# Entry to the S5 scan set-up on the vector engine, after the first layer norm of each layer

A Trainium2 kernel in raw Bass, reviewed for correctness before it was run.

## The reference

~~~python
import math
import jax
import jax.numpy as jnp
from jax import lax
import numpy as np
D_MODEL = 1024
BATCH = 1
SEQ = 512
DEPTH = 2
N_META = 16
BLOCK_Q = 128
MIX_WIDTH = D_MODEL // 2
V_HEAD_DIM = 64
MLA_HEADS = MIX_WIDTH // V_HEAD_DIM
QK_NOPE_DIM = 64
QK_ROPE_DIM = 32
QK_HEAD_DIM = QK_NOPE_DIM + QK_ROPE_DIM
Q_LORA_RANK = 3 * D_MODEL // 8
KV_LORA_RANK = D_MODEL // 4
ROPE_BASE = 10000.0
CONV_WIDTH = MIX_WIDTH
CONV_K = 3
S5_WIDTH = MIX_WIDTH
S5_GROUP = 16
S5_GROUPS = S5_WIDTH // S5_GROUP
S5_STATE = 64
N_BRANCH = 3
D_FF = 128 * ((8 * D_MODEL // 3 + 127) // 128)
ALPHA = (2.0 * DEPTH) ** 0.25
BETA = (8.0 * DEPTH) ** -0.25
LN_EPS = 1e-5
RMS_EPS = 1e-6
IN_SPLITS = (Q_LORA_RANK, KV_LORA_RANK, QK_ROPE_DIM, CONV_WIDTH, CONV_WIDTH, CONV_WIDTH, S5_WIDTH, N_BRANCH * D_MODEL)
D_IN = sum(IN_SPLITS)
kernel_name = "hybrid_mla_shortconv_s5_deepnorm_macaron"
def layer_norm(x, g, b):
    xf = x.astype(jnp.float32)
    mu = jnp.mean(xf, axis=-1, keepdims=True)
    var = jnp.mean(jnp.square(xf - mu), axis=-1, keepdims=True)
    y = (xf - mu) * lax.rsqrt(var + LN_EPS) * g.astype(jnp.float32) + b.astype(jnp.float32)
    return y.astype(x.dtype)
def rms_norm(x, g):
    xf = x.astype(jnp.float32)
    y = xf * lax.rsqrt(jnp.mean(jnp.square(xf), axis=-1, keepdims=True) + RMS_EPS) * g.astype(jnp.float32)
    return y.astype(x.dtype)
def swiglu(x, w_gate, w_up, w_down):
    return (jax.nn.silu(x @ w_gate) * (x @ w_up)) @ w_down
def rope(x, pos):
    d = x.shape[-1]
    inv_freq = ROPE_BASE ** (-jnp.arange(0, d, 2, dtype=jnp.float32) / d)
    ang = pos.astype(jnp.float32)[:, None] * inv_freq[None, :]
    cos = jnp.cos(ang)[None, :, None, :]
    sin = jnp.sin(ang)[None, :, None, :]
    xf = x.astype(jnp.float32)
    x1, x2 = xf[..., : d // 2], xf[..., d // 2:]
    return jnp.concatenate([x1 * cos - x2 * sin, x2 * cos + x1 * sin], axis=-1).astype(x.dtype)
def mla_branch(c_q_raw, c_kv_raw, k_rope_raw, q_norm_g, w_uq, kv_norm_g, w_ukv, w_out):
    B, L, _ = c_q_raw.shape
    pos = jnp.arange(L)
    q = (rms_norm(c_q_raw, q_norm_g) @ w_uq).reshape(B, L, MLA_HEADS, QK_HEAD_DIM)
    kv = (rms_norm(c_kv_raw, kv_norm_g) @ w_ukv).reshape(B, L, MLA_HEADS, QK_NOPE_DIM + V_HEAD_DIM)
    q = jnp.concatenate([q[..., :QK_NOPE_DIM], rope(q[..., QK_NOPE_DIM:], pos)], axis=-1)
    k_rope = rope(k_rope_raw[:, :, None, :], pos)
    k = jnp.concatenate([kv[..., :QK_NOPE_DIM], jnp.broadcast_to(k_rope, (B, L, MLA_HEADS, QK_ROPE_DIM))], axis=-1)
    v = kv[..., QK_NOPE_DIM:]
    pad = (-L) % BLOCK_Q
    padw = ((0, 0), (pad, 0), (0, 0), (0, 0))
    q, k, v = jnp.pad(q, padw), jnp.pad(k, padw), jnp.pad(v, padw)
    n_blocks = (L + pad) // BLOCK_Q
    scale = QK_HEAD_DIM ** -0.5
    outs = []
    for i in range(n_blocks):
        kend = (i + 1) * BLOCK_Q
        qs = q[:, i * BLOCK_Q: kend]
        s = jnp.einsum('bqhd,bkhd->bhqk', qs, k[:, :kend]).astype(jnp.float32) * scale
        qi = i * BLOCK_Q + jnp.arange(BLOCK_Q)
        ki = jnp.arange(kend)
        mask = (ki[None, :] <= qi[:, None]) & (ki[None, :] >= pad)
        s = jnp.where(mask[None, None], s, -1e30)
        p = jax.nn.softmax(s, axis=-1).astype(v.dtype)
        outs.append(jnp.einsum('bhqk,bkhd->bqhd', p, v[:, :kend]))
    o = jnp.concatenate(outs, axis=1)[:, pad:]
    return o.reshape(B, L, MLA_HEADS * V_HEAD_DIM) @ w_out
def short_conv_branch(xbar, b_gate, c_gate, conv_w, conv_b, w_out):
    L = xbar.shape[1]
    u = c_gate * xbar
    up = jnp.pad(u, ((0, 0), (CONV_K - 1, 0), (0, 0)))
    y = conv_b + sum(conv_w[j] * up[:, j: j + L] for j in range(CONV_K))
    return (b_gate * y) @ w_out
def _ssm_combine(e1, e2):
    a1r, a1i, b1r, b1i = e1
    a2r, a2i, b2r, b2i = e2
    ar = a2r * a1r - a2i * a1i
    ai = a2r * a1i + a2i * a1r
    br = a2r * b1r - a2i * b1i + b2r
    bi = a2r * b1i + a2i * b1r + b2i
    return (ar, ai, br, bi)
def s5_branch(u, a_re, a_im, log_dt, b_re, b_im, c_re, c_im, d, w_glu, b_glu, w_out):
    B, L, _ = u.shape
    f32 = jnp.float32
    uf = u.astype(f32).reshape(B, L, S5_GROUPS, S5_GROUP)
    a_re, a_im = a_re.astype(f32), a_im.astype(f32)
    dt = jnp.exp(log_dt.astype(f32))[:, None]
    mag = jnp.exp(dt * a_re)
    ab_re, ab_im = mag * jnp.cos(dt * a_im), mag * jnp.sin(dt * a_im)
    den = a_re * a_re + a_im * a_im
    nr, ni = ab_re - 1.0, ab_im
    coef_re = (nr * a_re + ni * a_im) / den
    coef_im = (ni * a_re - nr * a_im) / den
    b_re, b_im = b_re.astype(f32), b_im.astype(f32)
    bb_re = coef_re[..., None] * b_re - coef_im[..., None] * b_im
    bb_im = coef_re[..., None] * b_im + coef_im[..., None] * b_re
    bu_re = jnp.einsum('gnh,blgh->blgn', bb_re, uf)
    bu_im = jnp.einsum('gnh,blgh->blgn', bb_im, uf)
    shp = (1, L, S5_GROUPS, S5_STATE)
    elems = (jnp.broadcast_to(ab_re[None, None], shp), jnp.broadcast_to(ab_im[None, None], shp), bu_re, bu_im)
    _, _, xr, xi = lax.associative_scan(_ssm_combine, elems, axis=1)
    y = (jnp.einsum('ghn,blgn->blgh', c_re.astype(f32), xr)
         - jnp.einsum('ghn,blgn->blgh', c_im.astype(f32), xi)
         + d.astype(f32) * uf)
    y = jax.nn.gelu(y.reshape(B, L, S5_WIDTH).astype(u.dtype))
    y = y * jax.nn.sigmoid(y @ w_glu + b_glu)
    return y @ w_out
def hybrid_layer(x, ffn1_w_gate, ffn1_w_up, ffn1_w_down, ln1_g, ln1_b, w_in,
                 mla_q_norm_g, mla_w_uq, mla_kv_norm_g, mla_w_ukv, mla_w_o,
                 conv_w, conv_b, conv_w_out,
                 s5_a_re, s5_a_im, s5_log_dt, s5_b_re, s5_b_im, s5_c_re, s5_c_im, s5_d, s5_w_glu, s5_b_glu, s5_w_out,
                 w_o, ln2_g, ln2_b, ffn2_w_gate, ffn2_w_up, ffn2_w_down, ln3_g, ln3_b):
    B, L, _ = x.shape
    x = layer_norm(ALPHA * x + 0.5 * swiglu(x, ffn1_w_gate, ffn1_w_up, ffn1_w_down), ln1_g, ln1_b)
    proj = x @ w_in
    c_q, c_kv, k_rope, xbar, b_gate, c_gate, u_s5, gates = jnp.split(proj, np.cumsum(IN_SPLITS)[:-1].tolist(), axis=-1)
    y_a = mla_branch(c_q, c_kv, k_rope, mla_q_norm_g, mla_w_uq, mla_kv_norm_g, mla_w_ukv, mla_w_o)
    y_b = short_conv_branch(xbar, b_gate, c_gate, conv_w, conv_b, conv_w_out)
    y_c = s5_branch(u_s5, s5_a_re, s5_a_im, s5_log_dt, s5_b_re, s5_b_im, s5_c_re, s5_c_im, s5_d, s5_w_glu, s5_b_glu, s5_w_out)
    g = jax.nn.sigmoid(gates.reshape(B, L, N_BRANCH, D_MODEL))
    mixed = g[:, :, 0] * y_a + g[:, :, 1] * y_b + g[:, :, 2] * y_c
    x = layer_norm(ALPHA * x + mixed @ w_o, ln2_g, ln2_b)
    x = layer_norm(ALPHA * x + 0.5 * swiglu(x, ffn2_w_gate, ffn2_w_up, ffn2_w_down), ln3_g, ln3_b)
    return x
def setup_inputs(seed: int = 0) -> dict:
    key = jax.random.key(seed)
    keys = iter(jax.random.split(key, 48))
    f32 = jnp.float32
    def nrm(shape, scale):
        return jax.random.normal(next(keys), shape, f32) * scale
    def gain(shape):
        return 1.0 + nrm(shape, 0.01)
    Dp = DEPTH
    n_idx = jnp.arange(S5_STATE, dtype=f32)
    inp = {}
    inp["x"] = nrm((BATCH, SEQ, D_MODEL), 1.0)
    inp["meta"] = nrm((N_META, D_MODEL), 1.0)
    inp["ffn1_w_gate"] = nrm((Dp, D_MODEL, D_FF), D_MODEL ** -0.5)
    inp["ffn1_w_up"] = nrm((Dp, D_MODEL, D_FF), D_MODEL ** -0.5)
    inp["ffn1_w_down"] = nrm((Dp, D_FF, D_MODEL), BETA * D_FF ** -0.5)
    inp["ln1_g"] = gain((Dp, D_MODEL))
    inp["ln1_b"] = nrm((Dp, D_MODEL), 0.01)
    inp["w_in"] = nrm((Dp, D_MODEL, D_IN), D_MODEL ** -0.5)
    inp["mla_q_norm_g"] = gain((Dp, Q_LORA_RANK))
    inp["mla_w_uq"] = nrm((Dp, Q_LORA_RANK, MLA_HEADS * QK_HEAD_DIM), Q_LORA_RANK ** -0.5)
    inp["mla_kv_norm_g"] = gain((Dp, KV_LORA_RANK))
    inp["mla_w_ukv"] = nrm((Dp, KV_LORA_RANK, MLA_HEADS * (QK_NOPE_DIM + V_HEAD_DIM)), KV_LORA_RANK ** -0.5)
    inp["mla_w_o"] = nrm((Dp, MLA_HEADS * V_HEAD_DIM, D_MODEL), (MLA_HEADS * V_HEAD_DIM) ** -0.5)
    inp["conv_w"] = nrm((Dp, CONV_K, CONV_WIDTH), CONV_K ** -0.5)
    inp["conv_b"] = nrm((Dp, CONV_WIDTH), 0.01)
    inp["conv_w_out"] = nrm((Dp, CONV_WIDTH, D_MODEL), CONV_WIDTH ** -0.5)
    inp["s5_a_re"] = -0.5 * jnp.exp(nrm((Dp, S5_GROUPS, S5_STATE), 0.01))
    inp["s5_a_im"] = math.pi * n_idx + nrm((Dp, S5_GROUPS, S5_STATE), 0.01)
    inp["s5_log_dt"] = jax.random.uniform(next(keys), (Dp, S5_GROUPS), f32, math.log(1e-3), math.log(1e-1))
    inp["s5_b_re"] = nrm((Dp, S5_GROUPS, S5_STATE, S5_GROUP), (2 * S5_GROUP) ** -0.5)
    inp["s5_b_im"] = nrm((Dp, S5_GROUPS, S5_STATE, S5_GROUP), (2 * S5_GROUP) ** -0.5)
    inp["s5_c_re"] = nrm((Dp, S5_GROUPS, S5_GROUP, S5_STATE), (2 * S5_STATE) ** -0.5)
    inp["s5_c_im"] = nrm((Dp, S5_GROUPS, S5_GROUP, S5_STATE), (2 * S5_STATE) ** -0.5)
    inp["s5_d"] = nrm((Dp, S5_GROUPS, S5_GROUP), 1.0)
    inp["s5_w_glu"] = nrm((Dp, S5_WIDTH, S5_WIDTH), S5_WIDTH ** -0.5)
    inp["s5_b_glu"] = nrm((Dp, S5_WIDTH), 0.01)
    inp["s5_w_out"] = nrm((Dp, S5_WIDTH, D_MODEL), S5_WIDTH ** -0.5)
    inp["w_o"] = nrm((Dp, D_MODEL, D_MODEL), BETA * D_MODEL ** -0.5)
    inp["ln2_g"] = gain((Dp, D_MODEL))
    inp["ln2_b"] = nrm((Dp, D_MODEL), 0.01)
    inp["ffn2_w_gate"] = nrm((Dp, D_MODEL, D_FF), D_MODEL ** -0.5)
    inp["ffn2_w_up"] = nrm((Dp, D_MODEL, D_FF), D_MODEL ** -0.5)
    inp["ffn2_w_down"] = nrm((Dp, D_FF, D_MODEL), BETA * D_FF ** -0.5)
    inp["ln3_g"] = gain((Dp, D_MODEL))
    inp["ln3_b"] = nrm((Dp, D_MODEL), 0.01)
    return inp
def reference(x, meta, ffn1_w_gate, ffn1_w_up, ffn1_w_down, ln1_g, ln1_b, w_in,
              mla_q_norm_g, mla_w_uq, mla_kv_norm_g, mla_w_ukv, mla_w_o,
              conv_w, conv_b, conv_w_out,
              s5_a_re, s5_a_im, s5_log_dt, s5_b_re, s5_b_im, s5_c_re, s5_c_im, s5_d, s5_w_glu, s5_b_glu, s5_w_out,
              w_o, ln2_g, ln2_b, ffn2_w_gate, ffn2_w_up, ffn2_w_down, ln3_g, ln3_b):
    B = x.shape[0]
    h = jnp.concatenate([jnp.broadcast_to(meta[None].astype(x.dtype), (B, N_META, D_MODEL)), x], axis=1)
    for i in range(DEPTH):
        h = hybrid_layer(h, ffn1_w_gate[i], ffn1_w_up[i], ffn1_w_down[i], ln1_g[i], ln1_b[i], w_in[i],
                         mla_q_norm_g[i], mla_w_uq[i], mla_kv_norm_g[i], mla_w_ukv[i], mla_w_o[i],
                         conv_w[i], conv_b[i], conv_w_out[i],
                         s5_a_re[i], s5_a_im[i], s5_log_dt[i], s5_b_re[i], s5_b_im[i], s5_c_re[i], s5_c_im[i],
                         s5_d[i], s5_w_glu[i], s5_b_glu[i], s5_w_out[i],
                         w_o[i], ln2_g[i], ln2_b[i], ffn2_w_gate[i], ffn2_w_up[i], ffn2_w_down[i], ln3_g[i], ln3_b[i])
    return h[:, N_META:]
_drawn_inputs = setup_inputs
def setup_inputs(seed=0):
    import zlib
    import numpy as np
    out = dict(_drawn_inputs(seed))
    spreads = {}
    factors = {'ln1_g': 3.591,
     'ln1_b': 3.65,
     'mla_q_norm_g': 8.0,
     'mla_kv_norm_g': 8.0,
     'conv_b': 24.942,
     's5_a_re': 64.0,
     's5_a_im': 64.0,
     's5_log_dt': 64.0,
     's5_b_re': 64.0,
     's5_b_im': 64.0,
     's5_c_re': 64.0,
     's5_c_im': 64.0,
     's5_b_glu': 200.0,
     'ln2_g': 3.77,
     'ln2_b': 3.752,
     'ln3_g': 3.909,
     'ln3_b': 3.876}
    for name, (base, spread) in spreads.items():
        noise = np.random.default_rng([zlib.crc32(name.encode()), seed]).standard_normal(out[name].shape)
        drawn = base * np.exp(spread * noise) if base else spread * noise
        out[name] = jnp.asarray(drawn.astype(out[name].dtype))
    for name, factor in factors.items():
        out[name] = (out[name] * factor).astype(out[name].dtype)
    return out
~~~

## The kernel before

This version failed with a data race:

~~~text
RaceCondition: Single-core race (core 0)
WRITE(s5_decays_91) without proper synchronization with prior op READ(ln_in_74) which is DVE instruction #367, but this WRITE is only synchronized with DVE instructions through #366.
Prior Instruction I-12363 : DVE TensorTensor wait:S[ln_hi]>=R[DVE_tmp_12360] out=[dt.float32r@x_lo_50_set+3168:[[4224, 128], [1, 528]]] in=[dt.float32@ln_in_74_set+3168:[[4224, 128], [1, 528]], dt.float32@x_hi_49_set+3168:[[4224, 128], [1, 528]]] op=AluOpType.subtract  update:S[x_ready]++1
Current Instruction I-12368 : DVE Memset out=[dt.float32@s5_decays_91_set:[[1056, 128], [66, 16]]] mode=Const constant=0 
~~~

Parts that the change does not touch are left out, as marked.

~~~python
import numpy as np
import concourse.bass as bass
from concourse import mybir
from contextlib import ExitStack
P = 128
D_MODEL, SEQ, DEPTH, N_META = 1024, 512, 2, 16
L = SEQ + N_META
HALF = L // 2
MIX = D_MODEL // 2
HEADS, NOPE, ROPE, VDIM = 8, 64, 32, 64
QKD = NOPE + ROPE
QR, KVR = 3 * D_MODEL // 8, D_MODEL // 4
CONV_K = 3
GROUP, GROUPS, STATE = 16, 32, 64
D_FF = P * ((8 * D_MODEL // 3 + P - 1) // P)
ALPHA = (2.0 * DEPTH) ** 0.25
LN_EPS, RMS_EPS = 1e-5, 1e-6
KD, NF, MT = D_MODEL // P, D_FF // P, MIX // P
TC = 8
NC = L // TC
HC = NC // 2
PAIRS = GROUPS // 2
QT = [(i * P, min(P, L - i * P)) for i in range((L + P - 1) // P)]
NQ = len(QT)
VREG = (NQ - 1) * P
C_CKV = QR
C_KR = QR + KVR
C_XBAR = C_KR + ROPE
C_B = C_XBAR + MIX
C_C = C_B + MIX
C_U = C_C + MIX
C_G = C_U + MIX
KR_AT = 64
SLOTS = 4
RAW = 2
STATES_AT = 8
AHEAD = SLOTS - 1
PARTS = [(0, 8), (8, 8), (16, 6)]
PART_AT = [sum(2 * nf + KD for _, nf in PARTS[:n]) for n in range(len(PARTS))]
FFN_CH = 2 * NF + len(PARTS) * KD
TAKES = 2 * len(PARTS) * KD + KD
# ... lines 42 to 44 left out
B_CONV = B_M1 + N_M1
B_V = B_CONV + 3 * MT
B_GLU = B_V + 2
B_HEAD = B_GLU + MT
B_MERGE = B_HEAD + 4 * HEADS
B_WO = B_MERGE + 4 * KD
B_FFN2 = B_WO + KD
CH = B_FFN2 + FFN_CH
assert CH % SLOTS == 0 and not (B_M1 | B_HEAD | B_MERGE | B_WO | B_FFN2) % SLOTS
FFN_COLS = [c for _, nf in PARTS for c in [8 * P] * (2 * nf) + [nf * P] * KD]
COLS = (FFN_COLS + [8 * P] * (N_M1 + 3 * MT) + [HEADS * VDIM] * 2 + [MT * P] * MT
        + [3 * P, 2 * P, 8 * P, MT * P] * HEADS + [8 * P, MT * P] * (2 * KD) + [8 * P] * KD + FFN_COLS)
assert len(COLS) == CH
SWAPPED = 32 * (HEADS + 1)
CONV_PAIR = [0, 1, 2, 3, 0, 1, 2, 3, 0, 3, 0, 3]
CONV_AFTER = [max([k for k in range(n) if CONV_PAIR[k] == CONV_PAIR[n]], default=None) for n in range(3 * MT)]
ARENA_WORDS = 53100
PC_LN = 0
PC_QG, PC_KG = 48, 51
PC_CW, PC_CB = 53, 65
PC_GB, PC_D = 69, 73
PC_N = 77
TWO_PI_INV = float(np.float32(1 / (2 * np.pi)))
PI_A = 6.28125
PI_B = float(np.float32(np.round((2 * np.pi - PI_A) * 2 ** 20) / 2 ** 20))
PI_C = float(np.float32(2 * np.pi - PI_A - PI_B))
ROUND = 12582912.0
SIN_MAX = 3.1415925
# ... lines 73 to 93 left out
def build(nc, t):
    f32, f32r = mybir.dt.float32, mybir.dt.float32r
    ALU, ACT, AX = mybir.AluOpType, mybir.ActivationFunctionType, mybir.AxisListType
    ds = bass.ds
    ctx = ExitStack()
    with ctx:
        UNIT = L * 4
        base = (nc.sbuf_base + 31) // 32 * 32
        ctx.enter_context(nc.sbuf_tensor("arena", [P, ARENA_WORDS], f32))
# ... lines 103 to 120 left out
        U = lambda k: m0 + k * UNIT
# ... lines 122 to 151 left out
        X = at("s5_state", [P, 2, PAIRS, NC], f32, U(4))
# ... lines 153 to 165 left out
        K = at("s5_toeplitz", [P, MT, TC, P], f32, lfT_at)
# ... lines 167 to 177 left out
        V = at("v", [P, NQ, HEADS * VDIM], f32, U(36))
        PT = at("probs_T", [P, NQ, L], f32, U(41))
# ... lines 180 to 188 left out
        ps = ctx.enter_context(nc.psum_tensor("ps", [P, 8, 512], f32))
        pair = lambda k: ps[:, 2 * k:2 * k + 2, 0:HALF]
        two = lambda ap: ap.rearrange("p (h t) -> p h t", h=2)
        def sem(name):
            return ctx.enter_context(nc.semaphore(name))
        w_loaded = [sem(f"w_loaded{s}") for s in range(RAW)]
        w_rounded, w_split, chunk_done = sem("w_rounded"), sem("w_split"), sem("chunk_done")
        const_in, out_written, x_ready = sem("const_in"), sem("out_written"), sem("x_ready")
        tile_in = [sem(f"tile_in{k}") for k in range(KD)]
        par_in, s5p_in, b_in, c_in = sem("par_in"), sem("s5p_in"), sem("b_in"), sem("c_in")
# ... lines 199 to 240 left out
        def _(sp):
# ... lines 242 to 309 left out
            for k in range(KD):
                sp.wait_ge(x_ready, 3 * KD * DEPTH + k + 1)
                sp.dma_start(t["out"][k * P:(k + 1) * P, :], z[:, k, N_META:L]).then_inc(out_written, 16)
            sp.wait_ge(out_written, 16 * KD)
# ... lines 314 to 343 left out
        def _(pe):
# ... lines 345 to 389 left out
            def ffn(l, b0, w):
                x0 = l * 24 + w * 16
                for part, ((f0, nf), at_) in enumerate(zip(PARTS, PART_AT)):
# ... lines 393 to 396 left out
                    if part == 0:
                        pe.wait_ge(silu_done, n0 + 2)
                        pe.wait_ge(hid_done, n0 + 2)
                        first_products(l, [pair(k) for k in range(3)], bu, xh, xl, x_ready, x0)
                        split_ready(l, bu + 3)
                        product(pair(3), bu + 3, 0, xh, xl, KD, True, True).then_inc(chunk_done, 1)
# ... lines 403 to 451 left out
            def m1(l):
                pe.wait_ge(m1_taken, l * (N_M1 - 1) + 3)
                first_products(l, [pair(k) for k in range(3)], B_M1, xh, xl, x_ready, l * 24 + 8)
                for n in range(3, N_M1):
                    c = B_M1 + n
# ... lines 457 to 695 left out
        def _(act):
# ... lines 697 to 781 left out
            with act.Fori(0, DEPTH) as l:
                st = Steps(act, act_step, l, ACT_STEPS)
                act.wait_ge(x_ready, l * 24 + 8)
                act.dma_start(par[:], t["par"][ds(l, 1)].rearrange("a p c -> (a p) c")).then_inc(par_in, 16)
                act.dma_start(s5p[:, 0:3], t["s5_par"][ds(l, 1)].rearrange("a p k c -> (a p) k c")).then_inc(s5p_in, 16)
# ... lines 787 to 934 left out
        def _(dve):
            tt, ts, stt = nc.vector.tensor_tensor, nc.vector.tensor_scalar, nc.vector.scalar_tensor_tensor
            MUL, ADD, SUB = ALU.mult, ALU.add, ALU.subtract
# ... lines 938 to 943 left out
            def layer_norm(l, which, st, scale, last_chunk):
# ... lines 945 to 947 left out
                    dve.wait_ge(chunk_done, done_at(l, last_chunk(k)))
                    ins = stt(two(z[:, k]), pair(k % 2), scale, two(z[:, k]), MUL, ADD)
                    follow(ins, z_taken, t0 + (k + 3))
                if which == 1:
                    for k in range(KD):
                        ins = tt(z[:, k], xhf[:, k], xlf[:, k], ADD)
                    st.done(ins)
                take(0)
                take(1)
                st.done(tt(stat[:, 1], z[:, 0], z[:, 1], ADD))
                take(2)
                tt(stat[:, 1], stat[:, 1], z[:, 2], ADD).then_inc(ln_sums, 1)
                dve.wait_ge(ln_stat, n * 3 + 1)
                st.done(ts(two(stat[:, 0]), pair(2), 1.0 / (3 * P), None, MUL))
                st.done(tt(z[:, 3], z[:, 3], stat[:, 0], SUB))
                take(3)
                dev = lambda k: tt(z[:, k], z[:, k], stat[:, 0], SUB)
                square_of = lambda k, out: st.done(tt(out, z[:, k], z[:, k], MUL))
                add_sum = lambda k: tt(stat[:, 1], stat[:, 1], z[:, k], ADD)
                for k in (4, 0, 1, 2):
                    dev(k)
                st.done(stt(stat[:, 1], stat[:, 0], -3.0, stat[:, 1], MUL, ADD))
                add_sum(3)
                square_of(0, stat[:, 2])
                for k in range(3, KD - 1):
                    if k > 3:
                        take(k)
                        for j in {4: (5,), 5: (6, 7)}.get(k, ()):
                            dev(j)
                        add_sum(k)
                    dve.wait_ge(ln_square, n * 5 + (k - 2))
                    ins = tt(stat[:, 2], stat[:, 2], stat[:, 3 + k % 2], ADD)
                    if k < KD - 2:
                        st.done(ins)
                    if k in (4, 5):
                        square_of(k - 3, stat[:, 3 + (k + 1) % 2])
                        st.done(tt(stat[:, 2], stat[:, 2], stat[:, 3 + (k + 1) % 2], ADD))
                ins.then_inc(ln_sums, 1)
                take(KD - 1)
                dve.wait_ge(ln_stat, n * 3 + 2)
                st.done(ts(two(stat[:, 0]), pair(2), 1.0 / D_MODEL, None, MUL))
                st.done(tt(stat[:, 3], stat[:, 0], stat[:, 0], MUL))
                dve.wait_ge(ln_stat, n * 3 + 3)
                stt(two(stat[:, 2]), pair(3), 1.0 / D_MODEL, two(stat[:, 3]), MUL, SUB).then_inc(ln_var, 1)
                for k in range(2):
                    dev(k)
                dve.wait_ge(ln_sd, n + 1)
                st.done(nc.vector.reciprocal(stat[:, 1], stat[:, 2]))
                for k in range(KD + 1):
                    if k < KD:
                        tt(z[:, k], z[:, k], stat[:, 1], MUL).then_inc(ln_scaled, 1)
                    if k:
                        dve.wait_ge(ln_hi, n * KD + k)
                        tt(xl[:, k - 1], z[:, k - 1], xhf[:, k - 1], SUB).then_inc(x_ready, 1)
                    if k + 2 < KD:
                        st.done(dev(k + 2))
            def ffn(l, b0, w, st):
                if w == 0:
                    s5_parameters(l, st)
                    dve.wait_ge(b_in, l * 32 + 32)
                for part, ((f0, nf), at_) in enumerate(zip(PARTS, PART_AT)):
                    bu, bd = b0 + at_, b0 + at_ + 2 * nf
                    t0 = takes_at(l, 2 * w, part)
                    for f in range(nf):
                        n0 = (l * 2 + w) * NF + f0 + f
                        dve.wait_ge(silu_done, n0 + 3)
                        dve.wait_ge(chunk_done, done_at(l, bu + 2 * f + 1))
                        st.done(tt(two(glf[:, f]), two(glf[:, f]), pair(2 * (f % 2) + 1), MUL))
                        st.done(ts(gh[:, f], glf[:, f], 1.0, None, MUL))
                        tt(gl[:, f], glf[:, f], ghf[:, f], SUB).then_inc(hid_done, 1)
                        if part == 0:
                            tt(z[:, f], xhf[:, f], xlf[:, f], ADD)
                        if w == 0 and part == 0:
                            in_step(l, f, st)
                        if w == 0 and part == 1 and f < TC - 1:
                            out_step(l, f + 1, st)
                    if part == len(PARTS) - 1:
                        break
                    for d in range(KD):
                        dve.wait_ge(chunk_done, done_at(l, bd + d))
                        ins = stt(two(z[:, d]), pair(d % 2), 0.5 / ALPHA, two(z[:, d]), MUL, ADD)
                        follow(ins, z_taken, t0 + (d + 3))
                        if w == 0 and part == 0:
                            turn_step(l, d, st)
                layer_norm(l, 2 * w, st, 0.5 / ALPHA, lambda k: b0 + PART_AT[-1] + 2 * PARTS[-1][1] + k)
            def s5_parameters(l, st):
                q = lambda k: s5p[:, k]
                dve.wait_ge(dt_done, l + 1)
                tt(q(3), q(2), q(0), MUL)
                st.done(tt(q(4), q(2), q(1), MUL))
                st.done(ts(q(5), q(4), TWO_PI_INV, ROUND, MUL, ADD))
                st.done(ts(q(5), q(5), ROUND, None, SUB))
                for c in (PI_A, PI_B, PI_C):
                    st.done(stt(q(4), q(5), -c, q(4), MUL, ADD))
                ts(q(4), q(4), SIN_MAX, -SIN_MAX, ALU.min, ALU.max).then_inc(trig_in, 1)
                dve.wait_ge(trig_done, l + 1)
                st.done(tt(q(7), q(7), q(7), MUL))
                st.done(ts(q(7), q(7), -2.0, 1.0, MUL, ADD))
                tt(s5lam[:, 0], q(3), q(7), MUL)
                tt(s5lam[:, 1], q(3), q(6), MUL)
                mag, re, im = q(3), q(7), q(6)
                for k in range(3):
                    tt(q(8), re, re, MUL)
                    tt(q(9), im, im, MUL)
                    st.done(tt(q(10), re, im, MUL))
                    re, im, up = turn[:, 0], turn[:, 1], decay[:]
                    tt(up, mag, mag, MUL)
                    tt(re, q(8), q(9), SUB)
                    st.done(ts(im, q(10), 2.0, None, MUL))
                    mag = up
                tt(q(8), re, re, MUL)
                st.done(tt(q(9), im, im, MUL))
                st.done(tt(q(8), q(8), q(9), ADD))
                st.done(ts(q(8), q(8), -0.5, 1.5, MUL, ADD))
                tt(re, re, q(8), MUL)
                st.done(tt(im, im, q(8), MUL))
                tt(q(5), q(0), q(0), MUL)
                st.done(tt(q(8), q(1), q(1), MUL))
                st.done(tt(q(5), q(5), q(8), ADD))
                nc.vector.reciprocal(q(5), q(5))
                st.done(ts(q(8), s5lam[:, 0], -1.0, None, ADD))
                tt(q(3), q(8), q(0), MUL)
                tt(q(4), s5lam[:, 1], q(1), MUL)
                tt(q(6), s5lam[:, 1], q(0), MUL)
                st.done(tt(q(7), q(8), q(1), MUL))
                tt(q(3), q(3), q(4), ADD)
                st.done(tt(q(6), q(6), q(7), SUB))
                tt(s5cf[:, 0], q(3), q(5), MUL)
                tt(s5cf[:, 1], q(6), q(5), MUL)
                st.done(ts(q(11), q(8), 1.0, None, MUL))
            def cmul(st, out, ar, ai, br, bi, n):
                p4 = [tmp[:, k, 0:PAIRS * n].rearrange("p (q h) -> p q h", q=PAIRS) for k in range(4)]
                tt(p4[0], ar, br, MUL)
                tt(p4[1], ai, bi, MUL)
                tt(p4[2], ar, bi, MUL)
                st.done(tt(p4[3], ai, br, MUL))
                flat = len(out[0].shape) == 2
                f = (lambda ap: ap.rearrange("p q h -> p (q h)")) if flat else (lambda ap: ap)
                tt(out[0], f(p4[0]), f(p4[1]), SUB)
                st.done(tt(out[1], f(p4[2]), f(p4[3]), ADD))
            def each(ap, n):
                return ap.unsqueeze(2).to_broadcast([P, PAIRS, n])
            by_pair = lambda ap: ap.rearrange("p (q h) -> p q h", q=PAIRS)
            def in_step(l, j, st):
                own = [by_pair(bcomp[:, n]) for n in range(2)]
                if j == 0:
                    cmul(st, [bcomp[:, 0], bcomp[:, 1]], each(s5cf[:, 0], GROUP), each(s5cf[:, 1], GROUP), own[0],
                         own[1], GROUP)
                br, bi = own if j == 0 else [lfS[:, n, :, :, TC - j] for n in range(2)]
                cmul(st, [lfS[:, n, :, :, TC - 1 - j] for n in range(2)], each(s5lam[:, 0], GROUP),
                     each(s5lam[:, 1], GROUP), br, bi, GROUP)
                if j == TC - 1:
                    dve.sem_inc(lf_ready, 1)
            def turn_step(l, d, st):
                wr, wi = turns
                if d == 0:
                    cmul(st, [bS[:, 0], bS[:, 1]], each(s5cf[:, 0], 32), each(s5cf[:, 1], 32), by_pair(bS[:, 0]),
                         by_pair(bS[:, 1]), 32)
                    dve.memset(wr[:, :, 0:1], 1.0)
                    dve.memset(wi[:, :, 0:1], 0.0)
                    for n in range(2):
                        ins = ts(turns[n][:, :, 1], turn[:, n], 1.0, None, MUL)
                    st.done(ins)
                    return
                k = 2 ** (d - 1)
                w = min(k, NC - 1 - k)
                wk = [v[:, :, k:k + 1].to_broadcast([P, PAIRS, w]) for v in turns]
                cmul(st, [v[:, :, k + 1:k + 1 + w] for v in turns], wk[0], wk[1], wr[:, :, 1:1 + w],
                     wi[:, :, 1:1 + w], w)
            def out_step(l, j, st):
                if j == 1:
                    dve.wait_ge(c_in, l * 16 + 16)
                    dve.wait_ge(lf_turned, l * 8 + 8)
                    st.done(ts(cl[:, 0, 1], cl[:, 0, 1], -1.0, None, MUL))
                lr, li = (s5lam[:, n].unsqueeze(2).to_broadcast([P, PAIRS, 32]) for n in range(2))
                br, bi = (by_pair(cl[:, j - 1, n]) for n in range(2))
                p4 = [tmp[:, k] for k in range(4)]
                for dst, a, b in zip(p4, (lr, li, lr, li), (br, bi, bi, br)):
                    ins = tt(by_pair(dst), a, b, MUL)
                st.done(ins)
                tt(cl[:, j, 0], p4[0], p4[1], ADD)
                st.done(tt(cl[:, j, 1], p4[2], p4[3], SUB))
                if j == TC - 1:
                    dve.sem_inc(cl_ready, 1)
            def conv_tile(l, m, st):
                n0 = 3 * m
                def there(n):
                    dve.wait_ge(chunk_done, done_at(l, B_CONV + n0 + n))
                    return pair(CONV_PAIR[n0 + n])
                def taken(ins, n):
                    follow(ins, conv_taken, l * 3 * MT + (n0 + n + 1))
                taken(ts(two(stat[:, 0]), there(0), 1.0, None, MUL), 0)
                taken(tt(two(conv_u[:, 2:]), two(stat[:, 0]), there(1), MUL), 1)
                tap = lambda j: par[:, PC_CW + 4 * j + m:PC_CW + 4 * j + m + 1]
                st.done(ts(stat[:, 0], conv_u[:, 2:], tap(2), par[:, PC_CB + m:PC_CB + m + 1], MUL, ADD))
                for j in (1, 0):
                    st.done(stt(stat[:, 0], conv_u[:, j:j + L], tap(j), stat[:, 0], MUL, ADD))
                taken(tt(two(zlf[:, m]), two(stat[:, 0]), there(2), MUL), 2)
                split_tile(st, zh[:, m], zl[:, m], zlf[:, m]).then_inc(conv_done, 1)
            def scan_begin(l, st):
                dve.memset(decays[:, :, 0:1], 0.0)
                ts(decays[:, :, 1:NC], decay[:].unsqueeze(2).to_broadcast([P, PAIRS, NC - 1]), 1.0, None, MUL)
                st.done(dve.memset(X[:, :, :, 0:1].rearrange("p r q c -> p (r q) c"), 0.0))
                N = NC - 1
                t2 = [stat[:, n, 0:4 * N].rearrange("p (q c) -> p q c", q=4) for n in range(2)]
                for m in range(MT):
                    dve.wait_ge(f_ready, l * MT + (m + 1))
                    fr, fi = (ps[:, 2 * m + n, 0:4 * NC].rearrange("p (q c) -> p q c", q=4)[:, :, 0:N] for n in range(2))
                    wr, wi = (v[:, 4 * m:4 * m + 4, 1:NC] for v in turns)
                    gr, gi = (X[:, n, 4 * m:4 * m + 4, 1:NC] for n in range(2))
                    tt(gr, fr, wr, MUL)
                    tt(t2[0], fi, wi, MUL)
                    tt(gi, fi, wr, MUL)
                    follow(tt(t2[1], fr, wi, MUL), f_taken, l * MT + (m + 1))
                    tt(gr, gr, t2[0], ADD)
                    ins = tt(gi, gi, t2[1], SUB)
                    st.done(ins)
            def scan(l, st):
                for n in range(2):
                    y = X[:, n].rearrange("p q c -> p (q c)")
                    ins = nc.vector.tensor_tensor_scan(y, decays[:].rearrange("p q c -> p (q c)"), y, 0.0, MUL, ADD)
                st.done(ins)
            def scan_turned_back(l, m, st):
                a, b, c, d = (back[:, n] for n in range(4))
                wr, wi = (v[:, 4 * m:4 * m + 4].rearrange("p q c -> p (q c)") for v in turns)
                yr, yi = (X[:, n, 4 * m:4 * m + 4].rearrange("p q c -> p (q c)") for n in range(2))
                tt(a, yr, wr, MUL)
                tt(b, yi, wi, MUL)
                tt(c, yr, wi, MUL)
                st.done(tt(d, yi, wr, MUL))
                tt(yr, a, b, SUB)
                ins = tt(yi, c, d, ADD)
                if m < MT - 1:
                    st.done(ins)
                else:
                    follow(ins, scan_done, l + 1)
                    dve.memset(K[:], 0.0).then_inc(k_zero, 1)
            def latent_sums(l, st):
                for n, (src, k1, m0_) in enumerate(((cqf, 3, MT), (kvf, 2, MT + 3))):
                    for k in range(k1):
                        dve.wait_ge(m1_taken, l * (N_M1 - 1) + (m0_ + k + 5))
                        dst = stat[:, 3 + n] if k == 0 else stat[:, 0]
                        ins = tt(dst, src[:, k], src[:, k], MUL)
                        if k:
                            st.done(ins)
                            ins = tt(stat[:, 3 + n], stat[:, 3 + n], stat[:, 0], ADD)
                        if k < k1 - 1:
                            st.done(ins)
                    ins.then_inc(rms_sums, 1)
                dve.wait_ge(chunk_done, done_at(l, B_M1 + N_M1 - 1))
                src = pair((N_M1 - 1) % 4)
                tt(two(kr[64:96]), src[64:96], two(rope_cos[64:96]), MUL)
                follow(tt(two(stat[64:96, 2]), src[96:128], two(rope_sin[96:128]), MUL), kr_taken, l + 1)
                tt(kr[64:96], kr[64:96], stat[64:96, 2], ADD).then_inc(kr_done, 1)
                dve.wait_ge(rms_stat, l * 2 + 2)
                for n, width in enumerate((QR, KVR)):
                    ins = ts(two(stat[:, 3 + n]), pair(2 + n), 1.0 / width, RMS_EPS, MUL, ADD)
                ins.then_inc(rms_taken, 1)
            def latents_begin(l, st):
                for v in (kvh, kvl):
                    dve.memset(v[:, 2 * L:2 * L + P].bitcast(f32), 0.0)
                dve.wait_ge(rms_sd, l + 1)
                for n in range(2):
                    ins = nc.vector.reciprocal(stat[:, 3 + n], stat[:, 3 + n])
                st.done(ins)
            def latent_tiles(l, n, st):
                src, hi, lo, k1, col = ((cqf, cqh, cql, 3, PC_QG), (kvf, kvh3, kvl3, 2, PC_KG))[n]
                for k in range(k1):
                    g = par[:, col + k:col + k + 1]
                    st.done(tt(src[:, k], src[:, k], stat[:, 3 + n], MUL))
                    st.done(ts(hi[:, k], src[:, k], g, None, MUL))
                    stt(lo[:, k], src[:, k], g, hi[:, k].bitcast(f32), MUL, SUB).then_inc(lat_ready, 1)
            def s5_outputs(l, st):
                for m in range(MT):
                    dve.wait_ge(y_ready, l * MT + (m + 1))
                    half = lambda ap: ap.rearrange("p (h s) c -> p h s c", h=2)
                    stt(half(ug[:, :, m]), half(ug[:, :, m]), par[:, PC_D + m:PC_D + m + 1],
                        ps[:, 2 * (m % 2):2 * (m % 2) + 2, 0:HALF].rearrange("p h (s c) -> p h s c", s=TC // 2),
                        MUL, ADD).then_inc(y_taken, 1)
                tok = lambda ap: ap.rearrange("p (c s) -> p c s", s=TC)
                for m in range(MT):
                    dve.wait_ge(gelu_done, l * MT + (m + 1))
                    gelu = ug[:, :, m].rearrange("p s c -> p c s")
                    st.done(ts(tok(yh[:, m]), gelu, 1.0, None, MUL))
                    tt(tok(yl[:, m]), gelu, tok(yhf[:, m]), SUB).then_inc(y_split, 1)
                for m in range(MT):
                    dve.wait_ge(glu_sig, l * MT + (m + 1))
                    gelu = ug[:, :, m].rearrange("p s c -> p c s")
                    tt(tok(slf[:, m]), gelu, tok(stat[:, 2 + m % 2]), MUL).then_inc(glu_out, 1)
            def heads(l, st):
                scale = QKD ** -0.5
                at_head = lambda i, b: l * HEADS + i * 2 + b
                def rope_q(i, b):
                    dve.wait_ge(chunk_done, done_at(l, B_HEAD + 4 * b) + i * 8)
                    src = pair(3 - b)
                    tt(two(qT[64:96, b]), src[64:96], two(rope_cos[64:96]), MUL)
                    follow(tt(two(stat[64:96, 1 + b]), src[96:128], two(rope_sin[96:128]), MUL),
                           q_turned, at_head(i, b) + 1)
                    tt(qT[64:96, b], qT[64:96, b], stat[64:96, 1 + b], ADD).then_inc(q_ready, 1)
                def row_max(i, b, j):
                    q0, nq = QT[j]
                    col = NQ * b + j
                    dve.wait_ge(s_done, at_head(i, b) * NQ + (j + 1))
                    if nq == P:
                        diag, row, ax = ps[:, j % 2, q0:q0 + P], ps[:, j % 2, 0:q0 + P], AX.X
                    else:
                        diag, row, ax = ps[0:nq, 1, q0 - HALF:L - HALF], pair(0)[0:nq], AX.XY
                    st.done(tt(diag, diag, mask[0:nq, 0:nq], ADD))
                    st.done(nc.vector.tensor_reduce(small[0:nq, 0, col:col + 1], row, ax, ALU.max))
                    ts(small[0:nq, 1, col:col + 1], small[0:nq, 0, col:col + 1], -scale, None,
                       MUL).then_inc(nb_ready, 1)
                def normalise(i, b, j):
                    q0, nq = QT[j]
                    col, buf = NQ * b + j, (NQ * b + j) % 2
                    dve.wait_ge(p_exp, at_head(i, b) * NQ + (j + 1))
                    st.done(nc.vector.reciprocal(small[0:nq, 3, col:col + 1], small[0:nq, 2, col:col + 1]))
                    n = q0 + nq
                    ts(pr[0:nq, buf, 0:n], pr[0:nq, buf, 0:n], small[0:nq, 3, col:col + 1], None,
                       MUL).then_inc(p_ready, 1)
                def take_branch(i, b):
                    dve.wait_ge(conv_sig, at_head(i, b) + 1)
                    dve.wait_ge(chunk_done, done_at(l, B_HEAD + 4 * b + 3) + i * 8)
                    dst = mlf[:, ds(i * 2 + b, 1)].rearrange("p a (h t) -> p (a h) t", h=2)
                    stt(dst, two(stat[:, 0]), 1.0, pair(3 - b), ADD, MUL).then_inc(conv_mul, 1)
                def head(i, b, i_next, last=False):
                    row_max(i, b, 0)
                    row_max(i, b, 1)
                    normalise(i, b, 0)
                    normalise(i, b, 1)
                    row_max(i, b, 2)
                    row_max(i, b, 3)
                    normalise(i, b, 2)
                    normalise(i, b, 3)
                    row_max(i, b, 4)
                    take_branch(i, b)
                    normalise(i, b, 4)
                    if not last:
                        rope_q(i_next, 1 - b)
                rope_q(0, 0)
                with loop(dve, 0, HEADS // 2 - 1) as i:
                    st.enter(i, 30)
                    head(i, 0, i)
                    head(i, 1, i + 1)
                    st.leave(HEADS // 2 - 1)
                head(HEADS // 2 - 1, 0, HEADS // 2 - 1)
                head(HEADS // 2 - 1, 1, 0, last=True)
            def split_branches(l, st):
                for m in range(MT):
                    st.done(ts(sh[:, m], slf[:, m], 1.0, None, MUL))
                    tt(sl[:, m], slf[:, m], shf[:, m], SUB).then_inc(s_split, 1)
                dve.wait_ge(o_done, l * HEADS + HEADS)
                for m in range(MT):
                    st.done(ts(oh[:, m], olf[:, m], 1.0, None, MUL))
                    tt(ol[:, m], olf[:, m], ohf[:, m], SUB).then_inc(o_split, 1)
            def merge(l, st):
                with loop(dve, 0, KD // 2) as i:
                    st.enter(i, 6)
                    for b in range(2):
                        k = ds(i * 2 + b, 1)
                        flat = lambda ap: ap[:, k].rearrange("p a t -> p (a t)")
                        for r in range(2):
                            n = 2 * b + r
                            dve.wait_ge(gate_sig, l * 2 * KD + i * 4 + (n + 3))
                            dve.wait_ge(chunk_done, done_at(l, B_MERGE + 2 * n + 1) + i * 8)
                            ins = stt(two(stat[:, 2]), two(stat[:, n % 2]), 1.0, pair(2 * (n % 2) + 1), ADD, MUL)
                            follow(ins, merge_mul, l * 2 * KD + i * 4 + (n + 3))
                            st.done(tt(flat(mlf), flat(mlf), stat[:, 2], ADD))
                        st.done(ts(flat(mh), flat(mlf), 1.0, None, MUL))
                        tt(flat(ml), flat(mlf), flat(mhf), SUB).then_inc(mix_done, 1)
                    st.leave(KD // 2)
            dve.sem_inc(hid_done, 2)
            dve.sem_inc(z_taken, 2)
            dve.sem_inc(merge_mul, 2)
            dve.memset(eps_col[:], LN_EPS / ALPHA ** 2)
            dve.memset(ones[:], 1.0).then_inc(ones_set, 1)
            for k in range(KD):
                dve.wait_ge(tile_in[k], 16)
                ts(xh[:, k], z[:, k], 1.0, None, MUL).then_inc(first_hi, 1)
                dve.wait_ge(first_hi, k + 1)
                tt(xl[:, k], z[:, k], xhf[:, k], SUB).then_inc(x_ready, 1)
            dve.wait_ge(const_in, 16 * 5)
            with loop(dve, 0, DEPTH) as l:
                st = Steps(dve, dve_step, l, DVE_STEPS)
                ffn(l, B_FFN1, 0, st)
                scan_begin(l, st)
                latent_sums(l, st)
                scan(l, st)
                st.done(dve.memset(conv_u[:, 0:2], 0.0))
                scan_turned_back(l, 0, st)
                scan_turned_back(l, 1, st)
                conv_tile(l, 0, st)
                scan_turned_back(l, 2, st)
                scan_turned_back(l, 3, st)
                conv_tile(l, 1, st)
                latents_begin(l, st)
                latent_tiles(l, 0, st)
                conv_tile(l, 2, st)
                latent_tiles(l, 1, st)
                conv_tile(l, 3, st)
                s5_outputs(l, st)
                heads(l, st)
# ... lines 1349 to 1353 left out
ACT_STEPS, DVE_STEPS = 27, 429
_WEIGHTS = ("ffn1_w_gate", "ffn1_w_up", "ffn1_w_down", "w_in", "mla_w_uq", "mla_w_ukv", "mla_w_o", "conv_w_out",
# ... lines 1356 to 1392 left out
def kernel(**inputs):
# ... lines 1394 to 1397 left out
    t = {n: nc.dram_tensor(f"in_{n}", a.shape, mybir.dt.from_np(a.dtype), kind="ExternalInput").ap()
         for n, a in arrays.items()}
    t["out"] = nc.dram_tensor("out_T", (D_MODEL, SEQ), mybir.dt.float32, kind="ExternalOutput").ap()
# ... lines 1401 to 1404 left out
~~~

## The change

The decay table and the chunk states of the S5 scan lie in arena memory that earlier phases also use; the decay table shares bytes with the layer-norm buffer `z`. The change makes `scan_begin` wait until the layer norm has finished its last split of `z` into `xh` and `xl`, counted by `x_ready`. After that wait the vector engine may clear and fill `decays` and clear the first column of `X`.

~~~diff
--- before.py
+++ after.py
@@ -1144,8 +1144,9 @@
                     st.done(stt(stat[:, 0], conv_u[:, j:j + L], tap(j), stat[:, 0], MUL, ADD))
                 taken(tt(two(zlf[:, m]), two(stat[:, 0]), there(2), MUL), 2)
                 split_tile(st, zh[:, m], zl[:, m], zlf[:, m]).then_inc(conv_done, 1)
             def scan_begin(l, st):
+                dve.wait_ge(x_ready, l * 24 + 16)
                 dve.memset(decays[:, :, 0:1], 0.0)
                 ts(decays[:, :, 1:NC], decay[:].unsqueeze(2).to_broadcast([P, PAIRS, NC - 1]), 1.0, None, MUL)
                 st.done(dve.memset(X[:, :, :, 0:1].rearrange("p r q c -> p (r q) c"), 0.0))
                 N = NC - 1
~~~

## The check

The check is the build for the chip, then a run in the instruction-level simulator with its race detector on. The run must end, and the outputs must be finite and agree with the reference within bounds. The ways it can end:

A. it passes
B. a data race: two accesses to the same memory (SBUF, PSUM or DRAM) that nothing orders, a PSUM bank conflict among them
C. a semaphore race: a wait that different increments can meet, or an increment or clear that is not ordered with a wait and can change what the wait sees
D. deadlock or hang: instructions wait on each other for ever, whether the build finds the cycle, the simulator stops, or the run times out
E. NaN or inf turns up in an output or on the way
F. wrong values: finite, but they differ from the reference by more than the check allows
G. a read of memory that was never written or still holds another tile's data, or an access out of bounds
H. the build refuses the kernel: no space, an operand or instruction that the hardware rules do not allow, or a check of the builder such as low-precision accumulation
I. the chip stops the program with an error

## The review, before the run

**The reported pair.** The prior read is `tt(xl[:, k - 1], z[:, k - 1], xhf[:, k - 1], SUB)`. Its offset of 3168 elements is 6 × 528, so it is tile 6. The write is `dve.memset(decays[:, :, 0:1], 0.0)`.

The last wait before the memset was on `ln_hi`, which reaches back through the scalar engine only to the `z[:, 7]` multiply, instruction #366. The subtracts for tiles 6 and 7 follow it, and nothing confirmed them. Program order on one engine is not enough. The Trainium skill's page "VectorE: DVE Perf Modes" says the pipeline flush between instructions is not a data-visibility fence.

**Count of the new wait.** `x_ready` gains 8 in the prologue and 8 per layer norm, so 24 per layer.
- After the first layer norm of layer 0 it is 8 + 8 = 16, and the wait asks for 16.
- In layer 1 it is 8 + 24 + 8 = 40, and the wait asks for 24 + 16 = 40.

The threshold is the last increment, so both subtracts are covered, and any overlap with tile 7 is closed as well.

**Deadlock.** All eight increments come from vector instructions issued earlier in the same queue, and each subtract needs only `ln_hi`. The wait cannot block its own producers. The prologue already waits on an own-engine semaphore with `dve.wait_ge(first_hi, k + 1)`.

**Semaphore race.** Every visible increment of `x_ready` is on the vector engine, in order. The value is only raised, and no clear is visible.

**Other readers of `z` at this point.** The scalar engine reads `z` to make `xh`; `dve.wait_ge(ln_hi, n * KD + k)` with k = 8 covers all of that. The output DMAs read `z` only at thresholds 48 + k + 1, in the last layer norm of layer 1.

**The same tail after the other two norms.**
- After the second, the next vector work waits for `silu_done`. That follows PE products over all eight `x` tiles, each presumably gated by `x_ready` through `first_products`.
- After the third, `s5_parameters` waits for `dt_done`. The scalar engine reaches it behind `act.wait_ge(x_ready, l * 24 + 8)`.

Only `scan_begin` lacked such a path.

**Inside `scan_begin` and `scan`.**
- The column-0 memset and the fill of columns 1 to 65 are disjoint.
- `st.done` on the `X` memset orders both before the scan reads `decays`.
- `t2` in `stat[:, 0:2]` is reused only after `st.done(ins)` for each `m`.
- The scan ends in `st.done(ins)` before `X` is turned back.

**Later vector code.**
- `latent_sums` reuses `stat[:, 0]` after `st.done`.
- `scan_turned_back` reuses `back` after `st.done`.
- `conv_tile` orders each step with `taken` or `st.done`.
- `merge` orders `stat[:, 2]` with `follow`.

**Step counters.** The new line uses no step. Counting the `st.done` calls per layer:
- layer norms 64, FFN 88, parameters 24
- `in_step` 18, `turn_step` 17, `out_step` 15
- `scan_begin` 5, `latent_sums` 6, `scan` 1, `conv_u` 1
- turned back 7, conv 16 (one step in `split_tile`), latents 11, S5 outputs 4
- heads 120, branch splits 8, merge 24

The total is 429, equal to `DVE_STEPS`. The loop entries also agree: 30 per pair of heads and 6 per merge trip.

**Build, shapes, numerics.** No tile, operand or arithmetic changes. The threshold is the same kind of register expression as the neighbouring waits.

**Least trusted place.** The earlier run stopped in layer 0 at this memset, so that run says nothing about the aliases used afterwards. The addresses of `z` and of whatever shares it are in omitted lines. The visible handshakes look complete, with the FFN buffers released through `chunk_done`. A second overlap cannot be excluded from the visible text.

Chances: A 0.76, B 0.13, C 0.01, D 0.02, E 0.01, F 0.04, G 0.01, H 0.01, I 0.01.

Forecast: A

## The result

The version passed the check. It also gave the right result on a Trainium2 chip.

## Why

**The reported pair and its place.** The tool names a read of `ln_in_74` at offset 3168, which is 6 × 528, so it is tile 6 of `z`. The read is `tt(xl[:, k - 1], z[:, k - 1], xhf[:, k - 1], SUB)` at k = 7. The write is `dve.memset(decays[:, :, 0:1], 0.0)`.

The trip can be counted in vector instructions, leaving out waits and bare `sem_inc` calls:
- The prologue has 18 and `s5_parameters` has 50.
- The first `ffn` has 239 before its layer norm, and the layer norm has 61.

That makes 368. The last three are the `z[:, 7]` multiply (#366), the tile 6 subtract (#367) and the tile 7 subtract (#368). This agrees with the message, so the first run stopped in layer 0.

**Why #366 was the limit.** The last wait before the memset was `dve.wait_ge(ln_hi, n * KD + k)` with k = 8. It returns through another engine, in lines left out here; by the message, that path reaches the multiply of tile 7. It says nothing of the two subtracts issued after that multiply.

**What orders them now.** Each subtract carries `.then_inc(x_ready, 1)`, and the new line is `dve.wait_ge(x_ready, l * 24 + 16)`. The prologue gives 8 and each layer norm gives 8. After the first layer norm the value is 16 in layer 0 and 8 + 24 + 8 = 40 in layer 1. The wait asks for exactly these, so the tile 7 subtract (#368 in layer 0) must complete before the memset.

**Small slips around the threshold (all not run).**
- With `l * 24 + 15` tile 6 would be covered but not tile 7. Whether that matters depends on addresses in omitted lines. `decays` is 16 × 66 = 1056 words, two tiles long.
- With a plain 16 the wait would already be met in layer 1, where the count has reached 32 before the first layer norm begins. The race would remain there.
- With `l * 24 + 17` the vector engine would stop for good. The next increment is in the second layer norm, which stands later in code order on the same engine.

**The other layer norm tails.** After the third norm, the next `s5_parameters` waits on `dt_done`, and the scalar engine passes `act.wait_ge(x_ready, l * 24 + 8)` at the start of each layer. For l = 1 that is 32 = 8 + 24, the full count. After the second norm, `ffn` waits on `silu_done` before it writes. The products behind that wait use `x0 = l * 24 + w * 16`, which fits a count of 24l + 24 at the last tile. The waits inside `first_products` are in omitted lines.

**What the runs decide.** The two versions differ by one line. The one without it was stopped by the race detector, and the one with it passed. So the missing completion of the subtracts was the fault reported, and no later access in the kernel was reported as unordered.

**Not settled.** The runs do not show whether tile 7 also overlaps the bytes written, because only one pair was reported. Nor do they show whether the version before would have given wrong numbers on a chip.

## On a chip

A simulator pass alone does not show the chip's own rounding or timing; here the same version also gave the right result on a Trainium2 chip. The Trainium skill's page "VectorE: DVE Perf Modes" reports stale same-engine reads after a write when no semaphore stands between. It gives no measurement for a read by one instruction followed by a write by a later one, so what the unsynchronised version would do on a chip rests on nothing shown.

## The review in hindsight

The forecast was right. The deciding step was to turn offset 3168 into tile 6 and see that the `ln_hi` wait reaches only the `z[:, 7]` multiply, "instruction #366". The review then matched `l * 24 + 16` to the last increment in both layers, 16 and 40. It also checked that every increment comes earlier in the same queue, which closed the hang.

Two steps were thinner than they read. "The earlier run stopped in layer 0 at this memset" was stated without a count. Counting the vector instructions gives 368 before the memset and confirms it. The cited page was used to say program order is not enough, but its measured cases are writes followed by reads, while this pair is a read followed by a write. The tool's message alone carried that point.

Leaving 0.13 for a second race was reasonable, since the arena addresses are in omitted lines.

## What to carry to other kernels

When a buffer shares bytes with one from an earlier phase, list the instructions, on every engine and DMA queue, that may still touch the old data and ask which wait confirms each, even on the same engine. A wait that returns through another engine does not confirm instructions issued after the one that engine had waited for. When adding a wait, count the semaphore to its last needed increment in every trip, and check that each of those increments stands earlier in the waiter's queue or comes from an engine that does not itself wait, before that increment, for something later in the waiter's queue.
